# A change to a kernel

A Trainium2 kernel in raw Bass. Each change is traced through the code before it is run; then its result is given, and at the end why.

## The inputs

From the reference program:

~~~python
D_MODEL = 1024
BATCH = 1
SEQ = 1024
DEPTH = 1
N_HEADS = 8
HEAD_DIM = 64
ATT_WIDTH = N_HEADS * HEAD_DIM
PATTERNS = ((128, 1), (512, 4), (2048, 16))
SSM_GROUPS = 16
SSM_GROUP_CH = 16
SSM_WIDTH = SSM_GROUPS * SSM_GROUP_CH
SSM_STATE = 64
D_FF = 2048
CONV_W = 3
IN_WIDTH = 3 * ATT_WIDTH + SSM_WIDTH + 2 * D_MODEL
EPS = 1e-6
NEG_INF = -1e30
CHUNK = 128
A_GROUPS = 8
A_WIDTH = 512
A_HEAD = A_WIDTH // A_GROUPS
B_WIDTH = 512
CONV_WIDTH = 3
C_WIDTH = 512
POOL_WINDOWS = (2, 4, 8, 16)
C_GROUP = C_WIDTH // len(POOL_WINDOWS)
IN_TOTAL = 3 * A_WIDTH + 4 * B_WIDTH + 2 * C_WIDTH + 3 * D_MODEL
RMS_EPS = 1e-6
LN_EPS = 1e-5
_first_inputs = second_inputs
_narrow_inputs = second_inputs
_drawn_inputs = setup_inputs
def setup_inputs(seed=0):
    out = dict(first_inputs(seed))
    for name, value in second_inputs(seed + 1).items():
        if name != "x":
            out[name + "_2"] = value
    return out
def setup_inputs(seed=0):
    import zlib
    import numpy as np
    out = dict(_drawn_inputs(seed))
    spreads = {}
    factors = {'g_mix': 8.0,
     'b_gate': 8.0,
     'a_re': 64.0,
     'a_im': 46.8,
     'log_dt': 55.544,
     'b_re': 64.0,
     'b_im': 57.88,
     'c_re': 64.0,
     'c_im': 58.752,
     'b_glu': 8.0,
     'g_ffn': 5.034,
     'b_conv': 7.328}
    for name, (base, spread) in spreads.items():
        noise = np.random.default_rng([zlib.crc32(name.encode()), seed]).standard_normal(out[name].shape)
        drawn = base * np.exp(spread * noise) if base else spread * noise
        out[name] = __import__('jax').numpy.asarray(drawn.astype(out[name].dtype))
    for name, factor in factors.items():
        out[name] = (out[name] * factor).astype(out[name].dtype)
    return out
~~~

## The kernel

This version passes the check below. Parts that the changes do not touch are left out, as marked.

~~~python
from contextlib import ExitStack, contextmanager
import numpy as np
import concourse.bass as bass
from concourse import mybir
ACT = mybir.ActivationFunctionType
ALU = mybir.AluOpType
F32 = mybir.dt.float32
F32R = mybir.dt.float32r
P = 128
T = 1024
D = 1024
KD = D // P
HALF = 512
NB = 256
HEADS, HD = 8, 64
ATT = HEADS * HD
KA = ATT // P
# ... lines 18 to 21 left out
CHUNK = 8
NCH = T // CHUNK
# ... lines 24 to 28 left out
QB = T // P
# ... lines 30 to 32 left out
ROUND = 1.5 * 2**23
MASKED = -1e30
N_US, N_QKV, N_GATE, N_PROJ, N_OUT, N_FFN = 0, 1, 7, 15, 19, 23
N_V2, N_A, N_GA, N_B, N_GB, N_C, N_GC, N_WO, N_END = 55, 57, 61, 69, 77, 85, 89, 97, 101
# ... lines 37 to 44 stand in the diff
              conv_b_2=4)
ROWS_B = dict(w_conv=48, g_final=8, norm_g_2=8, conv_w_2=12, pool_scale_2=4)
def places(rows):
    at, out = 0, {}
# ... lines 49 to 52 left out
AHEAD = 1
RAISED = """gate_read qkv_read o_ready proj_read out_read down_read y_ready pv f_ready pa_read
    pb_read pc_read mb_ready mc_ready sa_ready sb_ready sc_ready pt0 sm_ready""".split()
# ... lines 56 to 70 left out
def constants():
# ... lines 72 to 78 left out
    bias = np.float32(delta)[None] * slopes[:, None, None] + np.float32(log8)[None]
    inv = np.stack([1.0 / np.minimum(np.arange(1, 17), w) for w in WINDOWS])
    return dict(
        k_ident=np.eye(P, dtype=np.float32),
        k_bias=np.ascontiguousarray(bias, np.float32),
        k_inv=np.ascontiguousarray(np.broadcast_to(inv[None], (P, 4, 16)), np.float32),
    )
def build(nc, a, out):
    ctx = ExitStack()
    with ctx:
        base = -(-nc.sbuf_base // 32) * 32
        kib = 1024
        def at(name, shape, offset, dt=F32):
            return nc.alloc_sbuf_tensor_at(name, shape, dt, offset=base + offset)
# ... lines 93 to 107 left out
        ident = keep("ident", [P, P])
# ... lines 109 to 163 left out
        yg = at("yg", [P, 2, T], 160 * kib)
# ... lines 165 to 169 left out
        v_st = at("v_st", [P, 2, QB, P], 120 * kib)
        bias = at("bias", [P, 2, T], 146 * kib + 512)
# ... lines 172 to 177 left out
        gate_st = at("gate_st", [P, 2, HALF], 178 * kib)
        ada_part = at("ada_part", [P, 2, NB], 182 * kib)
        o_tok = at("o_tok", [P, QB, ATT], 184 * kib)
        neg_max = at("neg_max", [P, 4], 204 * kib)
# ... lines 182 to 194 stand in the diff
        vg = at("vg", [P, QB, W2], 160 * kib)
        a_u = at("a_u", [P, 2, T], 176 * kib)
        a_z = at("a_z", [P, 2, T], 184 * kib)
        a_s = at("a_s", [P, T], 192 * kib)
# ... lines 199 to 206 left out
        o_ssq = at("o_ssq", [P, 3, QB], 68 * kib)
        tiles = [(h, qb) for h in range(HEADS) for long in range(QB - 1, QB // 2 - 1, -1) for qb in (long, QB - 1 - long)]
        NT = len(tiles)
        NH = QB
# ... lines 211 to 214 left out
            return pt_short if t % 2 else pt_long
        ps = ctx.enter_context(nc.psum_tensor("ps", [P, 4, T], F32))
        gates_d = nc.dram_tensor("gates_scratch", [2 * KD, P, T], F32).ap()
        h_d = nc.dram_tensor("h_scratch", [KD, P, T], F32).ap()
# ... lines 219 to 232 stand in the diff
            pool_done cz_read cp_ready ch_ready sa_ready pa_read sb_ready pb_read mb_ready sc_ready pc_read
            mc_ready m2_high m2_ready s5_in dt_ready lrdt_ready angle_ready turn_ready mod2_ready passed
            ln_var ln_std ch_done y_ready otr2 ostd orow""".split()
        s = {n: ctx.enter_context(nc.semaphore(n)) for n in names}
        def pair(name, n=2):
# ... lines 238 to 244 stand in the diff
        at_b, n_b = places(ROWS_B)
        assert n_a == P
        def col_a(name, j=0, n=1):
            return cols_a[:, at_a[name] + j:at_a[name] + j + n]
# ... lines 249 to 253 left out
        def slot(i):
            return ps[:, i, :]
        block = ctx.enter_context(nc.Block())
        @block.sync
        def _(sp):
            sp.dma_start(ident[:], a["k_ident"]).then_inc(s["const_in"], 16)
# ... lines 260 to 272 left out
            for sem in [s[n] for n in RAISED] + gate_out:
                sp.sem_inc(sem, AHEAD)
            def load(n, k, name, col, row=0, kc=KD):
                sp.wait_ge(s["w_split"], n - 1)
                sp.sem_inc(s["passed"], 1)
                sp.dma_start(raw[:, k, 0:kc, :],
                             weights(name, bass.ds(col, NB), row=row, k=kc)).then_inc(w_in_[k], 16)
            def load_qkv(m):
                load(N_QKV + m, (N_QKV + m) % 2, "w_in", m * NB)
            def load_gate(m):
                load(N_GATE + m, (N_GATE + m) % 2, "w_in", 3 * ATT + SSM + m * NB)
            def us_out():
                for cg in range(2):
                    sp.wait_ge(s["us_ready"], cg + 1)
                    sp.dma_start(us_d[cg], us[:, cg, :]).then_inc(s["s5_store"], 16)
            def chunks_back():
                sp.wait_ge(s["s5_store"], 32)
                for i in range(CHUNK):
                    sp.dma_start(u_c[GCH * i:GCH * i + GCH, :, :],
                                 us_d.rearrange("h (g c) (t k) -> t c (h g) k", c=GCH, t=CHUNK)[CHUNK - 1 - i])\
                      .then_inc(s["u_in"], 16)
            def taps_out():
                sp.wait_ge(s["s5_dve"], S5_DVE["zeros_ready"])
                sp.dma_start(taps_d[:, :, 0:CHUNK - 1, :].rearrange("(a g) c q e -> (g c) a (q e)", a=2), zeros[:])\
                  .then_inc(s["s5_store"], 16)
                sp.wait_ge(s["s5_act"], S5_ACT["taps_ready"])
                for i in range(CHUNK):
                    sp.dma_start(taps_d.rearrange("g c q e -> q c g e")[CHUNK - 1 + i],
                                 taps_s[GCH * i:GCH * i + GCH, :, :]).then_inc(s["s5_store"], 16)
            def toeplitz():
                sp.wait_ge(s["s5_store"], 16 * (3 + CHUNK))
                for i in range(CHUNK):
                    sp.dma_start(toep[GCH * i:GCH * i + GCH, :, :],
                                 taps_d.rearrange("g c q e -> c g (q e)")[:, :, GCH * i:GCH * i + P])\
                      .then_inc(s["s5_load"], 16)
            def chunks_out():
                sp.wait_ge(s["s5_act"], S5_ACT["yc_ready"] + 1)
                for i in range(CHUNK):
                    sp.dma_start(ys_d.rearrange("h (g c) (t k) -> t c (h g) k", c=GCH, t=CHUNK)[i],
                                 y_c[GCH * i:GCH * i + GCH, :, :]).then_inc(s["s5_store"], 16)
            def outputs_back():
                sp.wait_ge(s["s5_store"], 16 * (3 + 2 * CHUNK))
                for h in range(2):
                    sp.dma_start(yg[:, h, :], ys_d[h]).then_inc(s["s5_load"], 16)
            load_qkv(1)
            load_qkv(2)
            us_out()
            load_qkv(3)
            chunks_back()
# ... lines 322 to 340 stand in the diff
            def ada(b, half):
                sp.dma_start((ada_hi if half else ada_lo)[:],
                             weights("w_ada", bass.ds((N_ADA_EARLY + b) * NB, NB), row=half * D // 2, k=KD // 2))\
                  .then_inc(ada_in[half], 16)
            def proj(j):
                n = N_PROJ + j
                sp.wait_ge(s["w_split"], n - 1)
                sp.sem_inc(s["passed"], 1)
                sp.dma_start(raw[:, n % 2, 0:KA, :],
# ... lines 350 to 362 stand in the diff
            for pair in range(2):
                values_of(pair)
            load_gate(1)
            load_gate(2)
            for t in range(NT):
# ... lines 368 to 374 left out
                if t in (NT // 4 + 1, NT // 2 + 1):
                    pair = t // (2 * NH) + 1
                    sp.wait_ge(s["pv"], AHEAD + 2 * NH * (pair - 1))
                    for k in range(2):
                        sp.wait_ge(qkv_out[k], 16 * (KA + 2))
                    values_of(pair)
                m = t // NH + 3
                if t % NH == 3:
# ... lines 383 to 385 left out
                        proj(m - KD)
                h = t // NH + 2
                if t % NH == 5 and h < HEADS:
# ... lines 389 to 406 stand in the diff
            for j in range(1, 4):
                gates(j)
                if j == 2:
# ... lines 410 to 419 left out
            with sp.Fori(0, 4) as q:
# ... lines 421 to 423 left out
                for p in range(2):
                    for k in range(2):
                        n = 8 * q + N_FFN + 4 + 2 * p + k
                        sp.wait_ge(s["w_split"], n - 1)
# ... lines 428 to 476 left out
            for k in range(2):
                sp.wait_ge(row_out[k], 16 * QB // 2)
        @block.gpsimd
        def _(pool):
# ... lines 481 to 487 left out
            def split(n, k, landed, before=None, kc=KD, landed_ssm=None):
                src = raw[:, k]
# ... lines 490 to 495 left out
                for half, done in enumerate((s["w_half"], s["w_split"])):
                    c = slice(half * kc // 2, (half + 1) * kc // 2)
                    nc.gpsimd.tensor_scalar(w_h[:, k, c, :], src[:, c, :], 1.0, None, ALU.mult).then_inc(s["w_high"], 1)
                    pool.wait_ge(s["w_high"], 2 * n + half + 1)
                    nc.gpsimd.tensor_tensor(w_l[:, k, c, :], src[:, c, :],
                                            w_h[:, k, c, :].bitcast(F32), ALU.subtract).then_inc(done, 1)
            def single(n, kc=KD, landed_ssm=None):
                split(n, n % 2, 16 * (n // 2 + 1), units_before(n - 1) if n >= 2 else None, kc, landed_ssm)
            def pairs(n0, trips, kcs=(KD, KD)):
                m = len(kcs)
                with pool.Fori(0, trips) as i:
                    for k, kc in enumerate(kcs):
                        n = n0 + k
                        split(i * m + n, n % 2, i * (8 * m) + 16 * (n // 2 + 1),
                              i * (2 * m) + units_before(n - 1), kc)
            stage_step = Steps(pool, s["staged"])
# ... lines 512 to 518 stand in the diff
                                                   k_hh[other, e, :].bitcast(F32), ALU.subtract))
# ... lines 520 to 528 stand in the diff
            for h in range(2, HEADS):
                stage(h)
                single(N_GATE + h)
            for j in range(4):
                single(N_PROJ + j, KA + 2, 16 * (j // 2 + 1))
            single(N_OUT)
            single(N_OUT + 1)
# ... lines 536 to 538 left out
            single(N_A)
            single(N_A + 1)
# ... lines 541 to 543 left out
            for n in range(N_A + 2, N_GA):
                single(n)
            pairs(N_GA, 4, (KD, K2))
            pairs(N_B, 4)
            pairs(N_GB, 4, (KD, K2))
            pairs(N_C, 2)
            pairs(N_GC, 4, (KD, K2))
# ... lines 551 to 568 stand in the diff
                    pe.wait_ge(ready, base + (c + 1))
                    for cg in range(2):
                        for th in range(2):
                            tok = slice(HALF * th, HALF * th + HALF)
                            for p, (w, x) in enumerate(((w_h, high), (w_h, low), (w_l, high))):
                                last = nc.tensor.matmul(slot(slots[cg])[:, tok], w[:, k, c, P * cg:P * cg + P], x[:, c, tok],
                                                        start=(c == 0 and p == 0), stop=(c == kc - 1 and p == 2),
                                                        skip_group_check=True)
                        if c == kc - 1:
                            last.then_inc(s["gemm"], 1)
            def rows_chunk(dst, k, t0, t, c):
                tok = slice((t0 + t) * P, (t0 + t + 1) * P)
                for p, (w, x) in enumerate(((w_h, act_h), (w_h, act_l), (w_l, act_h))):
                    last = nc.tensor.matmul(dst[:, NB * t:NB * t + NB], x[:, c, tok], w[:, k, c, :],
# ... lines 583 to 590 left out
            def split_done(n):
                pe.wait_ge(s["w_split"], n + 1)
            def qkv_unit(j):
# ... lines 594 to 596 left out
                for th in range(2):
                    pe.wait_ge(s["qkv_read"], AHEAD + (2 * j + th - 1 if j else 0))
# ... lines 599 to 602 left out
                    last.then_inc(s["gemm"] if th else s["qkv_half"], 1)
            def gate_part(i):
                g, part = i // 2, i % 2
                j, th = g // 2, g % 2
                n = N_GATE + j // 2
                if j % 2 == 0 and th == 0 and part == 0:
                    split_done(n)
                if part == 0:
                    pe.wait_ge(s["gate_read"], AHEAD + g)
                tok = slice(HALF * th, HALF * th + HALF)
                for c in range(KD // 2 * part, KD // 2 * part + KD // 2):
                    for p, (w, x) in enumerate(((w_h, act_h), (w_h, act_l), (w_l, act_h))):
                        last = nc.tensor.matmul(slot(1)[:, HALF:T], w[:, n % 2, c, P * (j % 2):P * (j % 2) + P], x[:, c, tok],
                                                start=(c == 0 and p == 0), stop=(c == KD - 1 and p == 2))
                if part:
                    last.then_inc(s["gemm"] if th else s["gate_half"], 1)
# ... lines 619 to 700 left out
            def ada_row(i):
                pe.wait_ge(ada0_in[i], 32)
                dst = slot(i - SUMMED)[0:1, 0:2 * NB].rearrange("p (b n) -> p b n", b=2)
# ... lines 704 to 707 left out
            def ada_columns(i):
# ... lines 709 to 712 left out
                for b in (2 * i, 2 * i + 1):
                    dst = slot(2)[:, 2 * b:2 * b + 2]
# ... lines 715 to 735 left out
            def glu():
# ... lines 737 to 750 left out
            def scores(t):
# ... lines 752 to 763 left out
                last.then_inc(s["s_ready"], 1)
            def transposes(t):
                qb = tiles[t][1]
                src = prob_of(t)
                pe.wait_ge(s["p_ready"], t + 1)
                if t % 2:
                    pe.wait_ge(s["ptc0"], t // 2 + 1)
                elif t:
                    pe.wait_ge(s["ptshort"], t // 2)
                for b in range(min(4, qb + 1)):
                    last = nc.tensor.transpose(slot(2)[:, P * b:P * b + P], src[:, P * b:P * b + P], ident[:])
                last.then_inc(s["pt0"], 1)
                if qb >= 4:
                    if t:
                        pe.wait_ge(s["ptc1"], t // 2)
                    for b in range(4, qb + 1):
                        last = nc.tensor.transpose(slot(2)[:, P * b:P * b + P], src[:, P * b:P * b + P], ident[:])
                    last.then_inc(s["pt1"], 1)
            def values(t):
                h, qb = tiles[t]
                pair = h // 2
                if qb >= 4:
                    pe.wait_ge(s["ptc0"], t // 2 + 1)
                    pe.wait_ge(s["ptc1"], t // 2 + 1)
                else:
                    pe.wait_ge(s["ptshort"], t // 2 + 1)
                if t % (2 * NH) == 0:
                    pe.wait_ge(v_in[pair % 2], 16 * (pair // 2 + 1))
                if t >= 2:
                    pe.wait_ge(s["o_ready"], AHEAD + t - 1)
                dst = slot(3)[:, HALF * (t % 2):HALF * (t % 2) + HALF]
                src = prob_t_of(t)
                for b in range(qb + 1):
                    last = nc.tensor.matmul(dst[:, 0:HD], src[:, P * b:P * b + P],
                                            v_st[:, pair % 2, b, HD * (h % 2):HD * (h % 2) + HD],
                                            start=(b == 0), stop=(b == qb))
                last.then_inc(s["pv"], 1)
                if t % 4 == 3:
                    k = t // 4
                    pe.wait_ge(s["ada_summed"], SUMMED + k + 1)
                    ada(dst[:, HD:HD + 2], ada_part[:, k % 2]).then_inc(s["ada_done"], 1)
            for t in range(3):
                scores(t)
# ... lines 807 to 839 stand in the diff
                split_done(2 * i + N_OUT)
                product_pair((0, 1), 1, KD, act_h, act_l, s["merged_ready"])
                split_done(2 * i + N_OUT + 1)
                pe.wait_ge(s["proj_read"], AHEAD + KD)
                for cg in range(2):
                    product(slot(2 + cg), 0, cg, KD, act_h, act_l).then_inc(s["gemm"], 1)
            statistics(acc, 2 * (KD - 1), slot(3))
            everywhere(2, slot(3), 0)
            with pe.Fori(0, 4) as q:
                pe.wait_ge(s["down_read"], AHEAD + 8 * q)
                split_done(8 * q + N_FFN)
                product_pair((0, 1), 1, KD, act_h, act_l, s["u_ready"], KD)
                for p in range(2):
                    for b in range(2):
                        if p == 0 and b == 0:
                            continue
                        split_done(8 * q + N_FFN + 2 * p + b)
                        for cg in range(2):
                            if p:
                                pe.wait_ge(s["v_read"] if b else s["a_read"], 4 * q + cg + 1)
                            product(slot(2 * b + cg), 1 - b, cg, KD, act_h, act_l).then_inc(s["gemm"], 1)
# ... lines 861 to 863 left out
                for u in range(2, 8):
# ... lines 865 to 868 left out
                    product(slot(u % 4), 1 - (u // 2) % 2, u % 2, 4, in2_h, in2_l).then_inc(s["gemm"], 1)
# ... lines 870 to 876 left out
            for c in range(KD):
                pe.wait_ge(s["u_ready"], 2 * KD + c + 1)
# ... lines 879 to 984 left out
        def _(act):
# ... lines 986 to 1041 left out
            act.wait_ge(s["u_ready"], KD)
            for cg in range(2):
                act.wait_ge(s["gemm"], cg + 1)
                A.activation(us[:, cg, :].rearrange("p (t k) -> p k t", t=CHUNK),
                             slot(cg).rearrange("p (k t) -> p k t", t=CHUNK), ACT.Copy).then_inc(s["us_ready"], 1)
            def qkv(j):
                k = j % 2
                if j >= 2:
                    act.wait_ge(qkv_out[k], 16 * (j // 2))
                for th in range(2):
# ... lines 1052 to 1056 left out
                    A.activation(qkv_st[:, k, tok], slot(0)[:, tok], ACT.Copy).then_inc(s["qkv_read"], 1)
                act.wait_ge(s["qkv_read"], AHEAD + 2 * j + 2)
                if j < 2 * KA:
                    act.dma_start(qk_d[j], qkv_st[:, k, :]).then_inc(qkv_out[k], 16)
                else:
                    b, h = j // 2 - KA, j % 2
                    act.dma_start(v_d[4 * h:4 * h + 4, :, NB * b:NB * b + NB].rearrange("t p n -> p t n"),
                                  qkv_st[:, k, :].rearrange("p (t n) -> p t n", t=4)).then_inc(qkv_out[k], 16)
            def matrices():
                for i in range(2):
                    act.wait_ge(s["s5_pe"], S5_PE["drive_done"] + i)
                    A.activation(drive[:, 4 * i:4 * i + 4].rearrange("p j m n -> p (j m n)"), slot(1 + i), ACT.Copy)\
                     .then_inc(s["s5_act"], 1)
                act.wait_ge(s["s5_pe"], S5_PE["taps_done"])
                A.activation(taps_s[:].rearrange("p (j g) c -> p g j c", g=2),
                             slot(3).rearrange("p (g j c) -> p g j c", g=2, c=GCH)[:, :, 0:STILES, :], ACT.Copy)\
                 .then_inc(s["s5_act"], 1)
            def chunks_out():
                for i in range(2):
                    act.wait_ge(s["s5_pe"], S5_PE["y_done"] + i)
                    A.activation(y_c[:].rearrange("p (j g) k -> p g j k", g=2)[:, i],
                                 slot(1 + i).rearrange("p (j k) -> p j k", j=STILES), ACT.Copy)\
                     .then_inc(s["s5_act"], 1)
            def gelu():
                for ch in range(2):
                    act.wait_ge(s["s5_dve"], S5_DVE["y_read"] + ch)
                    A.activation(yg[:, ch, :], yg[:, ch, :], ACT.Gelu_apprx_tanh).then_inc(s["s5_act"], 1)
            def glu():
# ... lines 1085 to 1091 stand in the diff
                    behind[j]()
            def softmax(t):
                n = (tiles[t][1] + 1) * P
                act.wait_ge(s["sm_ready"], AHEAD + t + 1)
                if t >= 4:
                    act.wait_ge(s["o_ready"], AHEAD + t - 3)
                A.activation(prob_of(t)[:, 0:n], prob_of(t)[:, 0:n], ACT.Exp, scale=-1.0,
                             bias=neg_max[:, t % 4:t % 4 + 1], accum_out=den[:, t % 4:t % 4 + 1])\
                 .then_inc(s["p_ready"], 1)
            def transposed(t):
                qb = tiles[t][1]
                if qb >= 4:
                    act.wait_ge(s["pt1"], t // 2 + 1)
                else:
                    act.wait_ge(s["pt0"], AHEAD + t + 1)
                if t >= 2:
                    act.wait_ge(s["pv"], AHEAD + t - 1)
                keys = slice(HALF if qb >= 4 else 0, (qb + 1) * P)
                A.activation(prob_t_of(t)[:, keys], slot(2)[:, keys], ACT.Copy)\
                 .then_inc(s["ptc1"] if qb >= 4 else s["ptshort"], 1)
            def gate_logits(g):
                j, th = g // 2, g % 2
                if g >= 2:
                    act.wait_ge(gate_out[g % 2], AHEAD + 16 * (g // 2))
                if th:
                    act.wait_ge(s["gemm"], units_before(N_GATE) + j + 1)
                else:
                    act.wait_ge(s["gate_half"], j + 1)
                A.activation(gate_st[:, g % 2, :], slot(1)[:, HALF:T], ACT.Identity, bias=col_a("b_gate", j))\
                 .then_inc(s["gate_read"], 1)
            def gate_store(g):
# ... lines 1123 to 1151 stand in the diff
            for c in range(2):
                gate_sigmoid(c)
            for c in range(KD):
                act.wait_ge(s["mix_ready"], c + 1)
                A.activation(act_h[:, c, :], mix[:, 0, :], ACT.Copy).then_inc(s["mh_ready"], 1)
# ... lines 1157 to 1162 left out
            with act.Fori(0, 4) as q:
                for p in range(2):
                    for cg in range(2):
# ... lines 1166 to 1171 left out
                        A.activation(conv[:, cg, :], slot(cg), ACT.Identity,
                                     scale=cols_b[:, bass.ds(4 * q + (at_b["w_conv"] + c), 1)],
                                     bias=cols_a[:, bass.ds(4 * q + (at_a["b_conv"] + c), 1)]).then_inc(s["acc_ready"], 1)
# ... lines 1175 to 1178 left out
                    for cg in range(2):
                        c = 2 * p + cg
                        act.wait_ge(s["v_read"], 4 * q + c + 1)
                        A.activation(in2_h[:, c, :], ffn[:], ACT.Copy).then_inc(s["fh_ready"], 1)
# ... lines 1183 to 1191 left out
            A.activation(stat[:, 3, :], stat[:, 2, :], ACT.Sqrt, scale=1.0 / D, bias=eps_rms[:]).then_inc(s["std_ready"], 1)
# ... lines 1193 to 1282 left out
        def _(dve):
# ... lines 1284 to 1291 left out
            angles, turns, rest, comp = (prep[:, i, :, :] for i in range(4))
# ... lines 1293 to 1355 left out
            def norm(nu, g, shift, rstd):
# ... lines 1357 to 1361 left out
                for c in range(KD):
                    dve.wait_ge(s["hi_ready"], KD * nu + c + 1)
                    high = act_h[:, c, :].bitcast(F32)
# ... lines 1365 to 1409 left out
                v.tensor_tensor(krylov[:, m], krylov[:, m], tmp, op).then_inc(s["s5_dve"], 1)
# ... lines 1411 to 1416 left out
            v.tensor_scalar(ct[:, 2], ct[:, 1], -1.0, None, ALU.mult).then_inc(s["s5_dve"], 1)
# ... lines 1418 to 1422 left out
            dve.wait_ge(s["s5_pe"], S5_PE["taps_done"])
            dve.wait_ge(s["s5_dve"], S5_DVE["ct_ready"])
# ... lines 1425 to 1429 left out
            v.scalar_tensor_tensor(read_out[:, 1], read_out[:, 1], -1.0, tmp, ALU.mult, ALU.subtract)\
             .then_inc(s["s5_dve"], 1)
            dve.wait_ge(s["s5_pe"], S5_PE["bu_ready"])
            step(v.tensor_tensor(wa, cs, slot(1), ALU.mult))
            v.tensor_tensor(wb, sn, slot(1), ALU.mult).then_inc(s["s5_dve"], 1)
            dve.wait_ge(s["s5_pe"], S5_PE["bu_ready"] + 1)
            dve.wait_ge(s["s5_dve"], S5_DVE["read_out_ready"])
            step(v.tensor_tensor(wd, sn, slot(2), ALU.mult))
            v.tensor_tensor(we, cs, slot(2), ALU.mult).then_inc(s["s5_dve"], 1)
            dve.wait_ge(s["s5_dve"], S5_DVE["bu_read"] + 1)
# ... lines 1440 to 1444 left out
            dve.wait_ge(s["s5_pe"], S5_PE["local_done"])
            for x in (xre, xim):
                step(v.memset(by_state(x)[:, :, 0:1], 0.0))
            for x, (p, q, op) in ((xre, (cs, sn, ALU.subtract)), (xim, (sn, cs, ALU.add))):
# ... lines 1449 to 1451 left out
                if x is xre:
                    step(ins)
                else:
                    ins.then_inc(s["s5_dve"], 1)
            for ch in range(2):
                dve.wait_ge(s["s5_load"], 16 * (CHUNK + 2))
                v.scalar_tensor_tensor(yg[:, ch, :], us[:, ch, :], col_a("d_skip", ch), yg[:, ch, :], ALU.mult, ALU.add)\
                 .then_inc(s["s5_dve"], 1)
            for o in range(2):
                dve.wait_ge(s["s5_act"], S5_ACT["sig_ready"] + 1)
                v.tensor_tensor(yg[:, o, :], yg[:, o, :], sig[:, o, :], ALU.mult).then_inc(s["s5_dve"], 1)
            def smallest(t):
                h, qb = tiles[t]
# ... lines 1465 to 1471 stand in the diff
                    else:
                        dve.wait_ge(s["pt1"], (t - 4) // 2 + 1)
                dve.sem_inc(s["passed"], 1)
                v.tensor_tensor_reduce(out=prob_of(t)[:, 0:n], in0=slot(t % 2)[:, 0:n],
                                       in1=bias[:, h % 2, T - n:T], scale=-0.125, scalar=3e38,
                                       op0=ALU.add, op1=ALU.min,
                                       accum_out=neg_max[:, t % 4:t % 4 + 1]).then_inc(s["sm_ready"], 1)
            def near_half(t):
                dve.wait_ge(s["pt0"], AHEAD + t + 1)
                if t >= 2:
                    dve.wait_ge(s["pv"], AHEAD + t - 1)
                v.tensor_copy(pt_long[:, 0:HALF], slot(2)[:, 0:HALF]).then_inc(s["ptc0"], 1)
            def normalised(t):
                h, qb = tiles[t]
                dve.wait_ge(s["pv"], AHEAD + t + 1)
                step(v.reciprocal(rden[:, t % 4:t % 4 + 1], den[:, t % 4:t % 4 + 1]))
                src = slot(3)[:, HALF * (t % 2):HALF * (t % 2) + HALF]
# ... lines 1489 to 1493 left out
                v.tensor_scalar(o_tok[:, qb, HD * h:HD * h + HD], src[:, 0:HD],
                                rden[:, t % 4:t % 4 + 1], None, ALU.mult).then_inc(s["o_ready"], 1)
            def ada_chunks(k, chunks):
                part = ada_part[:, k % 2]
                for c in chunks:
# ... lines 1499 to 1508 left out
                        ins.then_inc(s["ada_half"], 1)
                        dve.wait_ge(s["ada_half"], k + 1)
                    elif c == KD - 1:
# ... lines 1512 to 1524 stand in the diff
            for k in range(2):
                dve.wait_ge(qkv_out[k], 16 * (KA + 2))
            for t in range(NT):
                if t % 2 and t + 1 < NT:
                    near_half(t + 1)
# ... lines 1530 to 1548 stand in the diff
                        c = 2 * b + cg
                        dve.wait_ge(s["gate_sig"], 4 * i + c + 1)
                        dve.wait_ge(s["gemm"], 8 * i + units_before(N_PROJ) + 4 * b + 2 * cg + 2)
                        step(v.tensor_tensor(mix[:, 0, :], slot(2 * cg), gate_in[:, cg, 0, :], ALU.mult))
                        v.tensor_tensor(mix[:, 1, :], slot(2 * cg + 1), gate_in[:, cg, 1, :], ALU.mult)\
                         .then_inc(s["proj_read"], 1)
                        dve.wait_ge(s["proj_read"], AHEAD + 4 * i + c + 1)
                        v.tensor_tensor(mix[:, 0, :], mix[:, 0, :], mix[:, 1, :], ALU.add).then_inc(s["mix_ready"], 1)
                        dve.wait_ge(s["mh_ready"], 4 * i + c + 1)
                        v.tensor_tensor(act_l[:, bass.ds(4 * i + c, 1), :].rearrange("p a n -> p (a n)"), mix[:, 0, :],
                                        act_h[:, bass.ds(4 * i + c, 1), :].rearrange("p a n -> p (a n)").bitcast(F32),
                                        ALU.subtract).then_inc(s["merged_ready"], 1)
# ... lines 1561 to 1714 left out
            for p in range(2):
                for cg in range(2):
# ... lines 1717 to 1721 left out
                    src, dst = x, other[:]
                    for j in range(c + 1):
# ... lines 1724 to 1726 left out
                        src, dst = dst, src
# ... lines 1728 to 1784 left out
~~~

## The check

Each version is built for the chip and then run in the instruction-level simulator with its race detector on. The run must end, and the outputs must be finite and agree with the reference within bounds. A version can fail by a data race, a semaphore race, a deadlock, NaN or inf, wrong values, a read of memory that it has not written, or a refusal by the build. The simulator fills memory that was never written with NaN and refuses most reads of bytes that still belong to an earlier tile.

## Change 1, to the kernel above

~~~diff
--- before.py
+++ after.py
@@ -37,8 +37,8 @@
 N_ADA_EARLY, N_ADA = 8, 24
 SUMMED = 2
 S5_PE = dict(cct_done=1, drive_done=2, taps_done=4, bu_ready=5, local_done=7, y_done=8, glu_done=10)
-S5_DVE = dict(zeros_ready=1, krylov_ready=2, ct_ready=4, read_out_ready=5, bu_read=6, x_ready=8, y_read=9, y_gated=11)
-S5_ACT = dict(drive_ready=1, taps_ready=3, yc_ready=4, y_active=6, sig_ready=8)
+S5_DVE = dict(zeros_ready=1, krylov_ready=2, ct_ready=4, read_out_ready=5, bu_read=6, x_ready=8, y_read=9, y_gated=11, y_low=13)
+S5_ACT = dict(drive_ready=1, taps_ready=3, yc_ready=4, y_active=6, sig_ready=8, y_high=10)
 def units_before(n):
     return 2 * n if n <= N_PROJ else 30 + 4 * (n - N_PROJ) if n <= N_OUT else 2 * n + 8
 ROWS_A = dict(b_ada=48, g_mix=8, b_gate=16, g_ffn=8, b_conv=16, c=8, a_re=8, a_im=8, d_skip=2, b_glu=2,
@@ -182,13 +182,14 @@
         den = at("den", [P, 4], 204 * kib + 32)
         rden = at("rden", [P, 4], 204 * kib + 64)
         sig = at("sig", [P, 2, T], 176 * kib)
-        y_back = at("y_back", [P, 2, T], 146 * kib + 512)
+        ysh_st = at("ysh_st", [P, 2, T], 168 * kib, F32R)
+        ysl_st = at("ysl_st", [P, 2, T], 176 * kib, F32R)
         o_h = at("o_h", [P, KA, T], 112 * kib, F32R)
-        o_l = at("o_l", [P, KA, T], 168 * kib, F32R)
+        o_l = at("o_l", [P, KA, T], 160 * kib, F32R)
         ys_h = at("ys_h", [P, 2, T], 96 * kib, F32R)
         ys_l = at("ys_l", [P, 2, T], 104 * kib, F32R)
         gate_in = at("gate_in", [P, 2, 2, T], 184 * kib)
-        mix = at("mix", [P, 2, T], 160 * kib)
+        mix = at("mix", [P, 2, T], 176 * kib)
         conv = at("conv", [P, 2, T], 192 * kib)
         ffn = at("ffn", [P, T], 200 * kib)
         ws_tok = at("ws_tok", [P, T], 120 * kib)
@@ -219,14 +220,15 @@
         x2_d = nc.dram_tensor("x2_scratch", [KD, P, T], F32).ap()
         qk_d = nc.dram_tensor("qk_scratch", [2 * KA, P, T], F32).ap()
         v_d = nc.dram_tensor("v_scratch", [QB, P, ATT], F32).ap()
-        yg_d = nc.dram_tensor("yg_scratch", [2, P, T], F32).ap()
+        ysh_d = nc.dram_tensor("ysh_scratch", [2, P, T], F32).ap()
+        ysl_d = nc.dram_tensor("ysl_scratch", [2, P, T], F32).ap()
         us_d = nc.dram_tensor("us_scratch", [2, P, T], F32).ap()
         ys_d = nc.dram_tensor("ys_scratch", [2, P, T], F32).ap()
         taps_d = nc.dram_tensor("taps_scratch", [GROUPS, GCH, 2 * CHUNK - 1, GCH], F32).ap()
         names = """vec_in const_in x_in late_in g_row_in dve act colt colt_read c_ready consts_ready tr
             h_ready h_out ada_done mod_ready mod_read sq_ready sq_used std_ready rstd_ready t_ready hi_ready
-            u_ready w_high w_half w_split gemm us_ready gate_read s5_pe s5_dve s5_act s5_store u_in s5_load qkv_read ys_ready staged s_ready sm_ready
-            p_ready pt0 pt1 ptc0 ptc1 pv o_ready otr oh_ready ot_ready ysh proj_read mix_ready mh_ready
+            u_ready w_high w_half w_split gemm us_ready gate_read s5_pe s5_dve s5_act s5_store u_in s5_load qkv_read staged s_ready sm_ready
+            p_ready pt0 pt1 ptc0 ptc1 pv o_ready otr oh_ready ot_ready proj_read mix_ready mh_ready
             merged_ready out_read acc_ready silu_ready a_read v_read fh_ready f_ready down_read x2_ready
             sums_ready ada_summed ada_half gate_half qkv_half gate_sig y_spill y_in ada_row row_copied ptshort ms2_ready diag_ready rstd2_ready wst_done wst_ready wst_masked v2_read vn_ready au_read sg_done sg_read az_read ap_ready
             ah_ready a_ready xb_read bc_read bz_read bg_read bp_ready bh_ready b_ready xc_read pooled
@@ -238,7 +240,7 @@
             return [ctx.enter_context(nc.semaphore(f"{name}{i}")) for i in range(n)]
         ada_in, w_in_, ws_in = pair("ada_in"), pair("w_in"), pair("ws_in")
         gate_out, gate_back = pair("gate_out"), pair("gate_back")
-        qkv_out, head_in, v_in = pair("qkv_out"), pair("head_in"), pair("v_in")
+        qkv_out, head_in, bias_in, v_in = pair("qkv_out"), pair("head_in"), pair("bias_in"), pair("v_in")
         h_back, x2_back, row_out = pair("h_back"), pair("x2_back"), pair("row_out")
         ada0_in, x2_out = pair("ada0_in", N_ADA_EARLY // 2), pair("x2_out")
         at_a, n_a = places(ROWS_A)
@@ -322,19 +324,14 @@
             taps_out()
             toeplitz()
             load_qkv(4)
-            load_qkv(5)
-            chunks_out()
-            outputs_back()
-            for ch in range(2):
-                sp.wait_ge(s["s5_dve"], S5_DVE["y_gated"] + ch)
-                sp.dma_start(yg_d[ch], yg[:, ch, :]).then_inc(s["y_spill"], 16)
             def head(h):
                 e, row = h % 2, slice(HD * (h % 2), HD * (h % 2) + HD)
                 for half in range(2):
                     dst = slice(HD * half, HD * half + HD)
                     sp.dma_start(q2[dst, e, :].bitcast(F32), qk_d[h // 2, row, :]).then_inc(head_in[e], 16)
                     sp.dma_start(k_ll[dst, e, :].bitcast(F32), qk_d[KA + h // 2, row, :]).then_inc(head_in[e], 16)
-                sp.dma_start(bias[:, e, :], a["k_bias"][h]).then_inc(head_in[e], 16)
+            def head_bias(h):
+                sp.dma_start(bias[:, h % 2, :], a["k_bias"][h]).then_inc(bias_in[h % 2], 16)
             def values_of(pair):
                 sp.dma_start(v_st[:, pair % 2], v_d[:, :, P * pair:P * pair + P].rearrange("t p n -> p t n"))\
                   .then_inc(v_in[pair % 2], 16)
@@ -350,13 +347,24 @@
                              weights("w_proj_att", bass.ds(j * NB, NB), k=KA)).then_inc(w_in_[n % 2], 16)
                 sp.dma_start(raw[:, n % 2, KA:KA + 2, :],
                              weights("w_proj_ssm", bass.ds(j * NB, NB), k=2)).then_inc(ws_in[n % 2], 16)
+            load_qkv(5)
+            chunks_out()
+            sp.wait_ge(s["s5_pe"], S5_PE["y_done"] + 1)
+            sp.wait_ge(qkv_out[0], 16 * (KA // 2 + 1))
+            for h in range(2):
+                head(h)
+            outputs_back()
             sp.wait_ge(s["s5_pe"], S5_PE["glu_done"] + 1)
+            for h in range(2):
+                head_bias(h)
             for half in range(2):
                 ada(0, half)
-            for k in range(2):
-                sp.wait_ge(qkv_out[k], 16 * KA)
-            for h in range(2):
-                head(h)
+            for ch in range(2):
+                sp.wait_ge(s["s5_act"], S5_ACT["y_high"] + ch)
+                sp.dma_start(ysh_d[ch], ysh_st[:, ch, :].bitcast(F32)).then_inc(s["y_spill"], 16)
+            for ch in range(2):
+                sp.wait_ge(s["s5_dve"], S5_DVE["y_low"] + ch)
+                sp.dma_start(ysl_d[ch], ysl_st[:, ch, :].bitcast(F32)).then_inc(s["y_spill"], 16)
             load_gate(0)
             for k in range(2):
                 sp.wait_ge(qkv_out[k], 16 * (KA + 1))
@@ -389,18 +397,20 @@
                     sp.wait_ge(s["s_ready"], NH * (h - 1))
                     sp.wait_ge(s["sm_ready"], AHEAD + NH * (h - 1))
                     head(h)
-            sp.wait_ge(s["sm_ready"], AHEAD + NT)
+                    head_bias(h)
+            sp.wait_ge(s["s_ready"], NT)
+            sp.wait_ge(s["y_spill"], 64)
             for ch in range(2):
-                sp.wait_ge(s["y_spill"], 32)
-                sp.dma_start(y_back[:, ch, :], yg_d[ch]).then_inc(s["y_in"], 16)
+                sp.dma_start(ys_h[:, ch, :].bitcast(F32), ysh_d[ch]).then_inc(s["y_in"], 16)
+                sp.dma_start(ys_l[:, ch, :].bitcast(F32), ysl_d[ch]).then_inc(s["y_in"], 16)
             def gates(j):
+                for th in range(2):
+                    sp.wait_ge(gate_out[th], AHEAD + 16 * (KD + 2 * j + 2))
                 for cg in range(2):
                     if j:
                         sp.wait_ge(s["proj_read"], AHEAD + 2 * j + cg - 1)
                     for g in range(2):
                         sp.dma_start(gate_in[:, cg, g, :], gates_d[g * KD + 2 * j + cg]).then_inc(gate_back[cg], 16)
-            for k in range(2):
-                sp.wait_ge(gate_out[k], AHEAD + 16 * 2 * KD)
             sp.wait_ge(s["otr"], KA)
             gates(0)
             proj(3)
@@ -512,7 +522,7 @@
             def stage(h):
                 e = h % 2
                 own, other = slice(0, HD), slice(HD, P)
-                pool.wait_ge(head_in[e], 5 * 16 * (h // 2 + 1))
+                pool.wait_ge(head_in[e], 4 * 16 * (h // 2 + 1))
                 q, k = q2[:, e, :], k_ll[:, e, :]
                 stage_step(nc.gpsimd.tensor_scalar(k_hh[:, e, :], q.bitcast(F32), 1.0, None, ALU.mult))
                 stage_step(nc.gpsimd.tensor_tensor(q2[other, e, :], q2[other, e, :].bitcast(F32),
@@ -520,9 +530,10 @@
                 stage_step(nc.gpsimd.tensor_scalar(q2[own, e, :], q2[own, e, :].bitcast(F32), 1.0, None, ALU.mult))
                 stage_step(nc.gpsimd.tensor_scalar(k_hh[:, e, :], k.bitcast(F32), 1.0, None, ALU.mult))
                 stage_step(nc.gpsimd.tensor_tensor(k, k.bitcast(F32), k_hh[:, e, :].bitcast(F32), ALU.subtract))
-            for n in range(N_GATE):
+            for n in range(N_GATE - 1):
                 single(n)
             stage(0)
+            single(N_GATE - 1)
             stage(1)
             single(N_GATE)
             single(N_GATE + 1)
@@ -551,18 +562,20 @@
             pairs(N_WO, 2)
         @block.tensor
         def _(pe):
-            def product_half(dst, k, cg, kc, high, low, th, kw=0, rest=None):
+            def product_half(dst, k, cg, kc, high, low, th, kw=0, rest=None, each=None):
                 tok = slice(HALF * th, HALF * th + HALF)
                 for c in range(kc):
                     if rest is not None and c == kc // 2:
                         split_done(rest)
+                    if each is not None:
+                        pe.wait_ge(each, c + 1)
                     for p, (w, x) in enumerate(((w_h, high), (w_h, low), (w_l, high))):
                         last = nc.tensor.matmul(dst[:, tok], w[:, k, kw + c, P * cg:P * cg + P], x[:, c, tok],
                                                 start=(c == 0 and p == 0), stop=(c == kc - 1 and p == 2))
                 return last
-            def product(dst, k, cg, kc, high, low, kw=0, rest=None):
+            def product(dst, k, cg, kc, high, low, kw=0, rest=None, each=None):
                 for th in range(2):
-                    last = product_half(dst, k, cg, kc, high, low, th, kw, None if th else rest)
+                    last = product_half(dst, k, cg, kc, high, low, th, kw, None if th else rest, None if th else each)
                 return last
             def product_pair(slots, k, kc, high, low, ready, base=0):
                 for c in range(kc):
@@ -807,33 +820,43 @@
             gate_part(0)
             pe.wait_ge(s["s5_dve"], S5_DVE["y_gated"] + 1)
             transposes(0)
+            def out_transposes(c, dst):
+                for t in range(QB):
+                    last = nc.tensor.transpose(dst[:, P * t:P * t + P], o_tok[:, t, P * c:P * c + P], ident[:])
+                last.then_inc(s["otr"], 1)
             for t in range(NT):
                 if t + 3 < NT:
                     scores(t + 3)
+                if t + 1 < NT - 2:
+                    gate_part(t + 1)
                 if t + 1 < NT:
-                    gate_part(t + 1)
                     transposes(t + 1)
+                if t == NT - 3:
+                    pe.wait_ge(s["sm_ready"], AHEAD + NT - 1)
+                    pe.wait_ge(s["o_ready"], AHEAD + 2 * NH)
+                    out_transposes(0, slot(0))
+                if t == NT - 2:
+                    gate_part(NT - 2)
                 values(t)
+            pe.wait_ge(s["ptshort"], NT // 2)
+            out_transposes(1, slot(2))
+            gate_part(NT - 1)
+            pe.wait_ge(s["o_ready"], AHEAD + NT)
+            out_transposes(2, slot(3))
+            pe.wait_ge(s["ot_ready"], 2)
+            out_transposes(3, slot(2))
+            pe.wait_ge(s["y_in"], 64)
             pe.wait_ge(s["gate_read"], AHEAD + 4 * KD)
-            pe.wait_ge(s["o_ready"], AHEAD + NT)
-            for c in range(KA):
-                for t in range(QB):
-                    last = nc.tensor.transpose(slot(c)[:, P * t:P * t + P], o_tok[:, t, P * c:P * c + P], ident[:])
-                last.then_inc(s["otr"], 1)
-            pe.wait_ge(s["ys_ready"], 2)
-            pe.wait_ge(s["ot_ready"], 2)
-            with pe.Fori(0, 2) as i:
-                for b in range(2):
-                    split_done(2 * i + N_PROJ + b)
-                    for cg in range(2):
-                        if b:
-                            pe.wait_ge(s["proj_read"], AHEAD + 4 * i + cg + 1)
-                        else:
-                            pe.wait_ge(s["proj_read"], AHEAD + 4 * i)
-                        product(slot(2 * cg + 1), 1 - b, cg, 2, ys_h, ys_l, kw=KA).then_inc(s["gemm"], 1)
-                        if b == 0 and cg == 0:
-                            pe.wait_ge(s["ot_ready"], KA)
-                        product(slot(2 * cg), 1 - b, cg, KA, o_h, o_l).then_inc(s["gemm"], 1)
+            for j in range(KA):
+                split_done(N_PROJ + j)
+                for cg in range(2):
+                    if j:
+                        pe.wait_ge(s["proj_read"], AHEAD + 2 * j + cg - 1)
+                    elif cg:
+                        pe.wait_ge(s["ot_ready"], KA)
+                    product(slot(2 * cg + 1), (N_PROJ + j) % 2, cg, 2, ys_h, ys_l, kw=KA).then_inc(s["gemm"], 1)
+                    first = s["ot_ready"] if j == 0 and cg == 0 else None
+                    product(slot(2 * cg), (N_PROJ + j) % 2, cg, KA, o_h, o_l, each=first).then_inc(s["gemm"], 1)
             pe.wait_ge(s["proj_read"], AHEAD + KD - 1)
             with pe.Fori(0, 2) as i:
                 pe.wait_ge(s["out_read"], AHEAD + 4 * i)
@@ -1085,7 +1108,12 @@
                 for o in range(2):
                     act.wait_ge(s["s5_pe"], S5_PE["glu_done"] + o)
                     A.activation(sig[:, o, :], slot(2 + o), ACT.Sigmoid, bias=col_a("b_glu", o)).then_inc(s["s5_act"], 1)
-            behind = {1: matrices, 5: chunks_out, 7: gelu, 8: glu}
+            def y_high():
+                act.wait_ge(s["s5_dve"], S5_DVE["y_gated"] + 1)
+                for o in range(2):
+                    A.activation(ysh_st[:, o, :].rearrange("p (k t) -> p k t", t=CHUNK),
+                                 yg[:, o, :].rearrange("p (t k) -> p k t", t=CHUNK), ACT.Copy).then_inc(s["s5_act"], 1)
+            behind = {1: matrices, 5: chunks_out, 7: gelu, 8: glu, 9: y_high}
             for j in range(3 * KA):
                 qkv(j)
                 if j in behind:
@@ -1123,29 +1151,28 @@
                 j, th = g // 2, g % 2
                 act.wait_ge(s["gate_read"], AHEAD + g + 1)
                 act.dma_start(gates_d[j, :, HALF * th:HALF * th + HALF], gate_st[:, g % 2, :]).then_inc(gate_out[g % 2], 16)
-            def y_high(o):
-                if o == 0:
-                    act.wait_ge(s["s_ready"], NT)
-                    act.wait_ge(s["y_in"], 32)
-                A.activation(ys_h[:, o, :].rearrange("p (k t) -> p k t", t=CHUNK),
-                             y_back[:, o, :].rearrange("p (t k) -> p k t", t=CHUNK), ACT.Copy).then_inc(s["ysh"], 1)
+            def o_high(c, src):
+                act.wait_ge(s["otr"], c + 1)
+                A.activation(o_h[:, c, :], src, ACT.Copy).then_inc(s["oh_ready"], 1)
             softmax(0)
             softmax(1)
             transposed(0)
             for t in range(NT):
                 if t + 1 < NT:
                     transposed(t + 1)
-                if t % 2 == 0:
+                if t % 2 == 0 and t < NT - 2:
                     gate_logits(t // 2)
                 if t + 2 < NT:
                     softmax(t + 2)
-                if t % 2:
+                if t % 2 and t < NT - 2:
                     gate_store(t // 2)
-                if t >= NT - 2:
-                    y_high(t - (NT - 2))
-            for c in range(KA):
-                act.wait_ge(s["otr"], c + 1)
-                A.activation(o_h[:, c, :], slot(c), ACT.Copy).then_inc(s["oh_ready"], 1)
+                if t == NT - 3:
+                    o_high(0, slot(0))
+            o_high(1, slot(2))
+            gate_logits(NT // 2 - 1)
+            gate_store(NT // 2 - 1)
+            o_high(2, slot(3))
+            o_high(3, slot(2))
             def gate_sigmoid(c):
                 act.wait_ge(gate_back[c % 2], 32 * (c // 2 + 1))
                 A.activation(gate_in[:, c % 2], gate_in[:, c % 2], ACT.Sigmoid).then_inc(s["gate_sig"], 1)
@@ -1465,7 +1492,7 @@
                 n = (qb + 1) * P
                 dve.wait_ge(s["s_ready"], t + 1)
                 if t % NH == 0:
-                    dve.wait_ge(head_in[h % 2], 5 * 16 * (h // 2 + 1))
+                    dve.wait_ge(bias_in[h % 2], 16 * (h // 2 + 1))
                 if t >= 4:
                     if t % 2:
                         dve.wait_ge(s["pt0"], AHEAD + t - 3)
@@ -1512,13 +1539,16 @@
                         ins.then_inc(s["ada_summed"], 1)
                     else:
                         step(ins)
-            def y_low(o):
-                dve.wait_ge(s["ysh"], o + 1)
-                v.tensor_tensor(ys_l[:, o, :].rearrange("p (k t) -> p k t", t=CHUNK),
-                                y_back[:, o, :].rearrange("p (t k) -> p k t", t=CHUNK),
-                                ys_h[:, o, :].bitcast(F32).rearrange("p (k t) -> p k t", t=CHUNK), ALU.subtract)\
-                 .then_inc(s["ys_ready"], 1)
-            dve.wait_ge(s["y_spill"], 32)
+            for o in range(2):
+                dve.wait_ge(s["s5_act"], S5_ACT["y_high"] + o)
+                v.tensor_tensor(ysl_st[:, o, :].rearrange("p (k t) -> p k t", t=CHUNK),
+                                yg[:, o, :].rearrange("p (t k) -> p k t", t=CHUNK),
+                                ysh_st[:, o, :].bitcast(F32).rearrange("p (k t) -> p k t", t=CHUNK), ALU.subtract)\
+                 .then_inc(s["s5_dve"], 1)
+            def o_low(c, src):
+                dve.wait_ge(s["oh_ready"], c + 1)
+                v.tensor_tensor(o_l[:, c, :], src, o_h[:, c, :].bitcast(F32), ALU.subtract).then_inc(s["ot_ready"], 1)
+            dve.wait_ge(s["y_spill"], 64)
             for t in range(3):
                 smallest(t)
             near_half(0)
@@ -1530,19 +1560,17 @@
                 if t + 3 < NT:
                     smallest(t + 3)
                 ada_chunks(t // 4, ((0, 1, 2), (3, 4, 5), (6, 7), ())[t % 4])
-                if t == NT - 1:
-                    for o in range(2):
-                        y_low(o)
                 normalised(t)
+                if t == NT - 3:
+                    o_low(0, slot(0))
+            o_low(1, slot(2))
+            o_low(2, slot(3))
+            o_low(3, slot(2))
+            for k in range(2):
+                dve.wait_ge(gate_out[k], AHEAD + 16 * 2 * KD)
             dve.wait_ge(s["mod2_ready"], 16)
             v.scalar_tensor_tensor(gain[:, 1], mod[:, 4 * KD:5 * KD], 1.0, col_a("g_ffn", 0, KD), ALU.add, ALU.mult)\
              .then_inc(s["mod_ready"], 1)
-            for k in range(2):
-                dve.wait_ge(gate_out[k], AHEAD + 16 * 2 * KD)
-            for c in range(KA):
-                dve.wait_ge(s["oh_ready"], c + 1)
-                v.tensor_tensor(o_l[:, c, :], slot(c), o_h[:, c, :].bitcast(F32), ALU.subtract).then_inc(s["ot_ready"], 1)
-            dve.wait_ge(s["ys_ready"], 2)
             with step.loop(2, 4) as i:
                 for b in range(2):
                     for cg in range(2):
~~~

### Trace

1. Hunks in order.
- Constants: `y_low=13` is added to S5_DVE, `y_high=10` to S5_ACT.
- SBUF: `y_back` goes; `ysh_st` at 168 KiB and `ysl_st` at 176 KiB arrive; `o_l` moves 168 to 160; `mix` moves 160 to 176.
- DRAM and semaphores: `yg_d` becomes `ysh_d`/`ysl_d`; `ys_ready` and `ysh` go, the `bias_in` pair arrives.
- SP: heads 0 and 1 load before `outputs_back`, bias is split off, four y spills, four y loads, per-j `gate_out` waits.
- Pool: head count 5 becomes 4, `stage(0)` moves before split 6.
- PE: `each` argument, output transposes interleaved with the last tiles, the projection unrolled.
- ACT: `y_high` behind j=9, `o_high` calls, last gate after `o_high(1)`.
- DVE: `bias_in` wait, y low parts early, `o_low` calls, `gate_out` waits moved.

2. Counters. S5_ACT: drive 1,2; taps 3; yc 4,5; y_active 6,7; sig 8,9; the two new Copies give 10,11. S5_DVE: `y_gated` 11,12, the new subtracts 13,14. Both match. The number of semaphores is unchanged (two out, two in).

3. Early heads. Does `qkv_out[0] >= 16*(KA//2+1)` = 48 cover heads 0 and 1? They read `qk_d[0]` (j=0) and `qk_d[4]` (j=4). `qkv_out[0]` counts j=0,2,4, so 48 is j=4. ACT waits `16*(j//2)` before reusing the sem, so only one DMA is in flight and the count is unambiguous. Closed.

4. Does `stage(0)` before split 6 close a cycle? It needs head_in[0]=64, which needs y_done+1, qkv j=4 and `chunks_out`, which needs ACT behind j=5. Unit j uses weight 1+j//2, so j=5 needs weight 3, and j=8,9 need weight 5. Pool has done 0..5. Only j=10,11 need weight 6. `load_qkv(5)` precedes the head wait. No cycle. Head loads now run before the `s5_store` wait that confirms `y_c` was read. The placements of `y_c`, `q2` and `k_ll` are left out, so this stays open as a residual risk.

5. y split. `y_high` waits 12, so the gated yg is finished and sig (176..184) has been read. It writes `ysh_st` 168..176. DVE waits 10+o and writes `ysl_st` 176..184 over dead sig. Spills wait `y_high`+ch and `y_low`+ch. Four DMAs give 64, and DVE waits `y_spill` 64 before `smallest`, hence before softmax, `pt` and gate_st writes that depend on it. Could `qkv_st` lie in 168..176? DVE writes prob and `pt_long` before its `qkv_out` waits but o_tok only after them, which suggests overlap with o_tok; the address itself is not printed.

6. Bias. `head_bias(h)` adds 16 to `bias_in[h%2]`; DVE waits `16*(h//2+1)`. A reload for h waits `sm_ready` AHEAD+NH*(h-1), so head h-2 has been read. The first load comes after glu_done+1, as before. Pool count 4*16 = 64 equals the four DMAs of `head`.

7. PE tail, NT=64.
- t=60: scores(63), gate_part(61), transposes(61), values(60).
- t=61: transposes(62), wait sm_ready 64, `out_transposes(0)` to slot 0, values(61).
- t=62: transposes(63), gate_part(62), values(62).
- t=63: values(63).
Is slot 0 free? Its last scores are tile 62; sm_ready 64 means smallest(62) has read it. o_ready 17 is heads 0,1 (16 tiles), exactly columns 0..127. Closed.

8. `out_transposes(1)` into slot 2: ptshort 32 is transposed(63); values(62) already waited ptc0 and ptc1 32. Heads 2,3 need o_ready 33; values(63) waited 63. `out_transposes(2)` into slot 3 waits 65. `out_transposes(3)` reuses slot 2 after ot_ready 2, so ACT and DVE have both read it. ACT on slot 2 beside DVE on slot 3 touches different banks.

9. Deadlock in the tail? ACT at t=61: transposed(62), softmax(63), gate_store(30), `o_high(0)`; otr 1 comes from PE t=61, whose p_ready 63 is softmax(62) of ACT t=60. DVE at t=61: near_half(62), normalised(61) needs values(61), then `o_low(0)` needs oh_ready 1. PE t=62 needs near_half(62), issued before it. Gate 31: gate_part(62) needs gate_read AHEAD+31, from gate_logits(30) at ACT t=60. gate_part(63) follows `out_transposes(1)` and gives the gemm that ACT awaits after `o_high(1)`. No cycle.

10. Overlays. `o_h` 112..128 over v_st 120..128: o_h[2] and o_h[3] follow otr 3, after all values. o_h[0] follows otr 1, after scores(63) in PE order; the Trainium skill says MATMULs complete in program order. `o_l` 160..176 presumably lies over prob and pt; the offsets are left out. If prob uses 160 upward with `pt_long` after it, o_l[0] meets tile 60's prob, already transposed, and o_l[1..3] follow later completions. `mix` 176..184 covers gate_st and ada_part: DVE waits both `gate_out` full counts, and gemm follows the last `ada` on PE.

11. Gate loads. `gates(j)` reads up to index KD+2j+1, so count KD+2j+2 is right: 10 at j=0, 16 at j=3. Each gate_out sem has one DMA in flight by gate_logits' wait. `gates(0)` over o_tok (184..200) waits otr 4.

12. y back. `ys_h` 96..104 and `ys_l` 104..112 load after s_ready 64 and y_spill 64; PE waits y_in 64. Is the DMA legal? Both sides are F32 by bitcast, so nothing casts; the skill's DMA page lets only gpsimd cast. The bytes were rounded to F32R by ACT and DVE before the spill. Whether the builder objects to a matmul F32R operand whose last writer is a DMA is not settled by the printed lines; the values themselves are right.

13. Projection. proj_read AHEAD+2j+cg-1: j=1,cg=0 gives AHEAD+1, the first pair read; j=3,cg=1 gives AHEAD+6, units 0..5, where slots 2,3 were last read by unit 5. Right. Slot 1 needs gate_read 33, waited. Slot 0 was freed by ot_ready 2. `each` waits ot_ready 1..4 on th=0, all four transposes already issued. Four gemm per j in the old order, so the DVE targets hold. Buffer `(N_PROJ+j)%2` gives 1,0,1,0, as `1-b` did.

14. Everything printed closes. The riskiest new access is `o_low(0)` writing 160..164 while tiles 62 and 63 are live; `pe` issuing `out_transposes(0, slot(0))` after transposes(62), with `dve.wait_ge(s["oh_ready"], c + 1)`, orders it. The residue is hidden placements (`y_c`, later users of 176..184) and the DMA-written F32R operand. The forecast is a pass.

Verdict before the run: it passes the check (chance of passing: 73 in 100).

### Result

The version passed the check. It also gave the right result on a Trainium2 chip.

## Why change 1 passed

A near version failed with a data race:

~~~text
RaceCondition: Single-core race (core 0)
WRITE(mix_137) without proper synchronization with prior op READ(gate_st_123) that updates gate_out0 to 257, but this WRITE only waited on gate_out0 >= 241. The prior op is SDMA packets on HWDGE queue of Activation (qActDynamicHW) engines 0,1,2,3,4,5,6,7,8,9,10,11,12,13,14,15 (#52 on engine 0).
Prior Instruction I-10177 : ACT DMACopy wait:S[gate_read]>=32 out=[dt.float32@gates_scratch_set+1966080:[[1024, 128], [1, 512]]] in=[dt.float32@gate_st_123_set:[[1024, 128], [1, 512]]] queue=qActDynamicHW mode=Copy oob_is_err=True cce_op=AluOpType.bypass single_packet=False ant_dge_precooked=True  update:S[gate_out0]+=16
[cut]
~~~

From that version to this one:

~~~diff
--- before.py
+++ after.py
@@ -1567,4 +1567,6 @@
             o_low(2, slot(3))
             o_low(3, slot(2))
+            for k in range(2):
+                dve.wait_ge(gate_out[k], AHEAD + 16 * 2 * KD)
             dve.wait_ge(s["mod2_ready"], 16)
             v.scalar_tensor_tensor(gain[:, 1], mod[:, 4 * KD:5 * KD], 1.0, col_a("g_ffn", 0, KD), ALU.add, ALU.mult)\
~~~

The place that the near version broke is `mix`. The change moves it to 176 KiB (176 to 184), over `gate_st` at 178 to 182. `gate_st` is the source of the asynchronous stores in `gate_store`.

At the same time `gates(0)` on SP no longer waits for all stores. It waits for `gate_out` 1 + 16*10 = 161. The chain through `gate_back` and `gate_sig` therefore no longer proves that the last stores have read `gate_st`.

The near version lacks exactly the DVE loop `dve.wait_ge(gate_out[k], AHEAD + 16 * 2 * KD)`. Its message names the pair: WRITE(mix) against READ(gate_st). The store waits `gate_read` >= 32, so g = 30, and its output offset 1966080 is 15 * 131072, row j = 15. It raises `gate_out0` to 257. The 241 is likely inherited from ACT's `gate_logits(30)`, which waits 1 + 16*15.

The restored loop waits 1 + 16*16 = 257 on both semaphores before any `mix` write. The rule comes from the message and from the DMA skill page: only the full completion count shows that a DMA has finished, so issuing it proves nothing. The earlier kernel held the same waits on DVE, and its `mix` at 160 to 168 did not touch `gate_st`.

The trace in hindsight. Step 10 decided it: "DVE waits both `gate_out` full counts" is the line whose absence fails. Step 11 has the matching number, 10 stores at j=0, hence 161 on SP, but does not connect it to `mix`.

Step 14 ranked `o_low(0)` as the riskiest access; the near run instead shows the `mix` write of step 10.

Step 4 (`y_c` placement), step 5 (`qkv_st` address) and step 10 (`prob`, `pt` offsets) rested on left-out lines. The pass leaves no fault reported there. Step 12's doubt about a DMA-written F32R operand is settled for this kernel only: the build accepts `ys_h` and `ys_l` loaded by DMA from the DRAM scratch `ysh_d` and `ysl_d`, and the chip run gave the right result.

To carry over. When a buffer is moved over the source of outgoing DMAs and another queue's full-count wait is loosened to partial counts, check that the new writer itself reaches the full completion count of every such DMA before its first write.
